# A change to a kernel

A Trainium2 kernel in Tile. Each change is traced through the code before it is run; then its result is given, and at the end why.

## The inputs

From the reference program:

~~~python
D_MODEL = 2048
BATCH = 1
SEQ = 512
DEPTH = 1
N_HEADS = 16
QK_NOPE_DIM = 128
QK_ROPE_DIM = 64
QK_HEAD_DIM = QK_NOPE_DIM + QK_ROPE_DIM
V_HEAD_DIM = 128
Q_LORA_RANK = 512
KV_LORA_RANK = 512
ROPE_THETA = 10000.0
Q_BLOCK = 128
POOL_WINDOWS = (2, 4, 8, 16)
POOL_GROUPS = 4
POOL_GROUP_DIM = D_MODEL // 8
POOL_WIDTH = POOL_GROUPS * POOL_GROUP_DIM
N_BRANCHES = 2
D_FF = (8 * D_MODEL + 3 * 256 - 1) // (3 * 256) * 256
EPS = 1e-6
IN_SPLITS = (Q_LORA_RANK, KV_LORA_RANK, QK_ROPE_DIM, POOL_WIDTH, N_BRANCHES * D_MODEL)
D_IN = sum(IN_SPLITS)
kernel_name = "hybrid_pool_mla_gated_block"
_drawn_inputs = setup_inputs
def setup_inputs(seed: int = 0) -> dict:
    key = jax.random.key(seed)
    ks = jax.random.split(key, 24)
    def w(k, shape, fan_in):
        return jax.random.normal(k, shape, jnp.float32) * fan_in ** -0.5
    def gain(k, shape):
        return 1.0 + 0.02 * jax.random.normal(k, shape, jnp.float32)
    L = DEPTH
    return {
        "x": jax.random.normal(ks[0], (BATCH, SEQ, D_MODEL), jnp.float32),
        "positions": jnp.broadcast_to(jnp.arange(SEQ, dtype=jnp.int32), (BATCH, SEQ)),
        "attn_norm_g": gain(ks[1], (L, D_MODEL)),
        "w_in": w(ks[2], (L, D_MODEL, D_IN), D_MODEL),
        "b_gate": 0.02 * jax.random.normal(ks[3], (L, N_BRANCHES * D_MODEL), jnp.float32),
        "q_a_norm_g": gain(ks[4], (L, Q_LORA_RANK)),
        "w_q_b": w(ks[5], (L, Q_LORA_RANK, N_HEADS * QK_HEAD_DIM), Q_LORA_RANK),
        "kv_a_norm_g": gain(ks[6], (L, KV_LORA_RANK)),
        "w_kv_b": w(ks[7], (L, KV_LORA_RANK, N_HEADS * (QK_NOPE_DIM + V_HEAD_DIM)), KV_LORA_RANK),
        "q_norm_g": gain(ks[8], (L, QK_HEAD_DIM)),
        "k_norm_g": gain(ks[9], (L, QK_HEAD_DIM)),
        "w_attn_o": w(ks[10], (L, N_HEADS * V_HEAD_DIM, D_MODEL), N_HEADS * V_HEAD_DIM),
        "w_pool_grp": w(ks[11], (L, POOL_GROUPS, POOL_GROUP_DIM, POOL_GROUP_DIM), POOL_GROUP_DIM),
        "pool_scale": gain(ks[12], (L, POOL_GROUPS, POOL_GROUP_DIM)),
        "w_pool_o": w(ks[13], (L, POOL_WIDTH, D_MODEL), POOL_WIDTH),
        "w_out": w(ks[14], (L, D_MODEL, D_MODEL), D_MODEL),
        "ffn_norm_g": gain(ks[15], (L, D_MODEL)),
        "w_ffn_gate": w(ks[16], (L, D_MODEL, D_FF), D_MODEL),
        "w_ffn_up": w(ks[17], (L, D_MODEL, D_FF), D_MODEL),
        "w_ffn_down": w(ks[18], (L, D_FF, D_MODEL), D_FF),
    }
def setup_inputs(seed=0):
    import zlib
    import numpy as np
    out = dict(_drawn_inputs(seed))
    spreads = {}
    factors = {'attn_norm_g': 5.137,
     'b_gate': 8.0,
     'q_a_norm_g': 23.265,
     'kv_a_norm_g': 23.655,
     'q_norm_g': 21.419,
     'k_norm_g': 22.076,
     'pool_scale': 16.274,
     'ffn_norm_g': 14.948}
    for name, (base, spread) in spreads.items():
        noise = np.random.default_rng([zlib.crc32(name.encode()), seed]).standard_normal(out[name].shape)
        drawn = base * np.exp(spread * noise) if base else spread * noise
        out[name] = __import__('jax').numpy.asarray(drawn.astype(out[name].dtype))
    for name, factor in factors.items():
        out[name] = (out[name] * factor).astype(out[name].dtype)
    return out
~~~

## The kernel

This version passes the check below. Parts that the changes do not touch are left out, as marked.

~~~python
import math
from contextlib import ExitStack
import concourse.bass as bass
import concourse.tile as tile
from concourse import mybir
from concourse._compat import with_exitstack
F32 = mybir.dt.float32
F32R = mybir.dt.float32r
I32 = mybir.dt.int32
AF = mybir.ActivationFunctionType
ALU = mybir.AluOpType
AX = mybir.AxisListType
S = 512
NT = S // 128
D = 2048
KT = D // 128
# ... lines 17 to 19 left out
FT = D_FF // 128
# ... lines 21 to 27 left out
RAW_BUFS, WSP_BUFS = 3, 5
WS_BUFS = 4
WARM = 8
FILLS = (2, 1, 2, 1, 2, 1, 1, 6)
class Unit:
    def __init__(self, ap, n, piece):
        self.ap, self.n = ap, n
        self.pieces = [Piece(self, o, piece) for o in range(0, n, piece)]
        self.ready = False
class Piece:
    def __init__(self, unit, off, n):
        self.unit, self.off, self.n = unit, off, n
        self.first, self.last = None, -1
        self.beside = False
# ... lines 42 to 45 left out
class Step:
    def __init__(self, run, i):
        self.run, self.first, self.last, self.unit = run, i, -1, None
class Program:
    def __init__(self):
        self.items, self.pieces, self.before, self.after = [], [], {}, {}
    def item(self, run, pieces=(), post=(), pre=()):
        i = len(self.items)
        self.items.append(run)
        for p in pieces:
            if not isinstance(p, Piece):
                self.pieces.append(Step(p, i))
                continue
            if p.first is None:
                p.first = i
                self.pieces.append(p)
            p.last = i
        for d, f in post:
            self.after.setdefault(i + d, []).append(f)
        for d, f in pre:
            self.before.setdefault(max(0, i - d), []).append(f)
    def emit(self, load, split, start):
        units = list(dict.fromkeys(p.unit for p in self.pieces if p.unit))
        place = {u: n for n, u in enumerate(units)}
        nu = npc = cur = 0
        def load_next():
            nonlocal nu
            load(units[nu])
            nu += 1
        start(load_next)
        for i, run in enumerate(self.items):
            for f in self.before.get(i, ()):
                f()
            while npc < len(self.pieces):
                p = self.pieces[npc]
                if p.unit:
                    cur = place[p.unit]
                while nu < len(units) and nu < cur + RAW_BUFS:
                    load_next()
                if p.first > i and sum(q.last >= i for q in self.pieces[max(0, npc - 64):npc]) >= WSP_BUFS:
                    break
                split(p) if p.unit else p.run()
                npc += 1
            run()
            for f in self.after.get(i, ()):
                f()
        for i in sorted(k for k in self.after if k >= len(self.items)):
            for f in self.after[i]:
                f()
@with_exitstack
def hybrid_block(ctx, tc, xT, pos, wcq, wckv, wkr, wu, wgp0, wgp, wga, wga3, wgrp, wpo, wq, wkv, wao, wo,
# ... lines 97 to 99 left out
    ctx.enter_context(tc.manual_schedule(engines={mybir.EngineType.PE}))
    const = ctx.enter_context(tc.tile_pool(name="const", bufs=1))
    slots = ctx.enter_context(tc.tile_pool(name="slots", bufs=36))
    dram = ctx.enter_context(tc.tile_pool(name="dram", bufs=1, space=bass.MemoryType.DRAM))
    psum = ctx.enter_context(tc.tile_pool(name="psum", bufs=2, space=bass.MemoryType.PSUM))
    phase = ExitStack()
    keep_ctx = ExitStack()
    keep = keep_ctx.enter_context(tc.tile_pool(name="keep", bufs=1))
    stage = phase.enter_context(tc.tile_pool(name="stage", bufs=1))
    work = phase.enter_context(tc.tile_pool(name="work", bufs=1))
    SETS = ("aacc", "bbcd")
    BANKS = {"a": 2, "b": 2, "c": 3, "d": 1}
    def slot(dt=F32, name="s"):
        return slots.tile([128, 2, 512], dt, name=name, tag="s")
    def ps(tag):
        return psum.tile([128, 512], F32, name="ps" + tag, tag=tag, bufs=BANKS[tag])
# ... lines 116 to 125 stand in the diff
            tag = f"k{ntag[0]}"
        return const.tile(shape, F32, name=tag, tag=tag, bufs=bufs)
    def split(hi, lo, src, scale=None):
        if scale is None:
            act.copy(out=hi, in_=src)
            dve.tensor_tensor(out=lo, in0=src, in1=hi.bitcast(F32), op=ALU.subtract)
        else:
            act.activation(out=hi, in_=src, func=AF.Copy, scale=scale)
            dve.scalar_tensor_tensor(out=lo, in0=src, scalar=scale, in1=hi.bitcast(F32),
                                     op0=ALU.mult, op1=ALU.subtract)
    def load_unit(u):
        if u.ready:
            return
        u.raw = stage.tile([128, 1024], F32, name="raw", tag="raw", bufs=RAW_BUFS)
        r = u.raw[:, :u.n]
        nc.sync.dma_start(r, u.ap.rearrange("p a n -> p (a n)"))
    def split_piece(p):
        if p.unit.ready:
            return
        p.t = stage.tile([128, 2, 512], F32R, name="wsp", tag="wsp", bufs=WSP_BUFS)
        raw = p.unit.raw[:, p.off:p.off + p.n]
        if p.beside:
            v = p.t.rearrange("p a (n d) -> p (a n) d", d=128)
            split(v[:, :, 0:64], v[:, :, 64:128], raw.rearrange("p (n d) -> p n d", d=64))
        else:
            split(p.t[:, 0, :p.n], p.t[:, 1, :p.n], raw)
# ... lines 152 to 154 left out
    prog = Program()
    def gemm(units, rhs, tags, post, pre=(), hooks=None, nm=4, last=False, ahead=None, tail=None):
# ... lines 157 to 161 left out
        def step(ks, ms):
            def run():
                if ks[0] == 0 and not acc:
                    acc.extend(ps(t) for t in tags[:nm])
# ... lines 166 to 172 left out
        for k in range(nk - tail):
            if hooks and k in hooks:
                hooks[k]()
            prog.item(step([k], range(nm)), ([lambda k=k: ahead(k)] if ahead else []) + [pieces[k]], (), pre(k) if callable(pre) else pre if k == 0 else ())
        ks = list(range(nk - tail, nk))
        lead = pre(nk - 1) if callable(pre) else ()
        if last:
            for m in range(nm):
                prog.item(step(ks, [m]), [pieces[k] for k in ks], [(0, lambda m=m: post(acc, m))], lead)
        else:
            prog.item(step(ks, range(nm)), ([lambda: ahead(nk - 1)] if ahead else []) + [pieces[k] for k in ks],
                      [(0, lambda: [post(acc, m) for m in range(nm)])], lead)
    def column(units, rhs, tag, post, pre=()):
# ... lines 186 to 189 left out
        def step(j):
            def run():
                if j == 0:
                    acc.append(ps(tag))
# ... lines 194 to 201 left out
        return [lambda j=j: prog.item(step(j), [pieces[j]], [(0, lambda: post(acc[0]))] if j == n - 1 else (),
# ... lines 203 to 210 left out
    posi = const.tile([128, NT], I32, name="posi")
# ... lines 212 to 219 left out
    def rsqrt(o, in_):
        pool.tensor_tensor(out=o, in0=in_, in1=mhalf[:, :o.free_size()], op=ALU.pow)
    def token_sums(o, acc, tag):
        box = []
        def run():
            box.append(ps(tag))
            for t in range(NT):
                pe.matmul(box[0][:, 2 * t:2 * t + 2], acc[:, t * 128:(t + 1) * 128], ones[:, 0:2],
                          start=True, stop=True)
        def post():
            dve.tensor_copy(o, box[0][:, 0:2 * NT].rearrange("p (t two) -> p t two", two=2)[:, :, 0])
        return run, post
    def token_bc(o, v, tag, make=None):
        dg = [None]
        def prepare():
            dg[0] = make() if make else tmp()
            for t in range(NT):
                dve.tensor_scalar(out=dg[0][:, t * 128:(t + 1) * 128], in0=ident, scalar1=v[:, t:t + 1],
                                  scalar2=None, op0=ALU.mult)
        def run():
            p = ps(tag)
            pe.matmul(p, ones, dg[0], start=True, stop=True)
            dve.tensor_copy(o, p)
        return prepare, run
    def mean_square(s, n):
        dve.tensor_scalar(out=s, in0=s, scalar1=1.0 / n, scalar2=EPS, op0=ALU.mult, op1=ALU.add)
    def square_sum(acc, src, first):
        if first:
            act.activation(out=acc, in_=src, func=AF.Square)
        else:
            sq = tmp()
            act.activation(out=sq, in_=src, func=AF.Square)
            dve.tensor_tensor(out=acc, in0=acc, in1=sq, op=ALU.add)
    HK = KT // 2
    LO, HI = slice(0, 256), slice(256, 512)
    class Run:
        def __init__(self):
            self.loads, self.steps, self.extra = [], [], {}
        def macro(self, m):
            n = len(self.loads)
            self.loads.extend((m, x) for x in LOADS)
            for i in m.order:
                self.steps.append((m, i, n + NEED[i]))
        def plain(self, m):
            for u in range(m.nu):
                self.loads.append((m, u))
                self.steps.append((m, u, len(self.loads)))
        def spread(self, first, count, work):
            for n, f in enumerate(work):
                self.extra.setdefault(first + n * count // len(work), []).append(f)
        def load_to(self, n):
            while self.nload < min(len(self.loads), n):
                m, x = self.loads[self.nload]
                m.load(x)
                self.nload += 1
# ... lines 275 to 281 stand in the diff
                    nprep += 1
                m.product(i)
                late, deferred[:] = deferred[:], []
                m.post(i)
                for f in self.extra.get(n, []) + late:
                    f()
            for f in deferred:
                f()
            deferred.clear()
    T = {}
    class Operands:
        def __init__(self, key, j, top, bot, temp, skip=()):
            self.skip = skip
            self.T, self.j, self.t, self.b, self.temp = T.setdefault(key, {}), j, top, bot, temp
        def difference(self):
            self.d = self.temp("d")
            dve.tensor_tensor(out=self.d[:, :, LO], in0=self.t[:, :, HI], in1=self.t[:, :, LO], op=ALU.subtract)
        def sums(self):
            t, b, d = self.t, self.b, self.d
            dve.tensor_tensor(out=d[:, :, HI], in0=b[:, :, HI], in1=d[:, :, LO], op=ALU.subtract)
            dve.tensor_tensor(out=d[:, :, LO], in0=t[:, :, HI], in1=b[:, :, HI], op=ALU.subtract)
            dve.tensor_tensor(out=b[:, :, LO], in0=b[:, :, LO], in1=d[:, :, HI], op=ALU.subtract)
        def part(self, i):
            x, c = {1: (self.t, LO), 5: (self.d, LO), 2: (self.b, LO),
                    6: (self.d, HI), 7: (self.d, LO), 3: (self.b, HI), 4: (self.b, LO)}[i]
            r = slot(F32R, "T")
            split(r[:, :, LO], r[:, :, HI], x[:, :, c])
            self.T[i, self.j] = r
        def steps(self):
            return [self.difference] + [lambda i=i: self.part(i) for i in (1, 5, 2) if i not in self.skip] + [self.sums] + \
# ... lines 312 to 325 stand in the diff
    acts = {}
    def load_acts(dst, f):
        pool.dma_start(dst, F_d[f])
    def load_act(f):
        r = acts[f] = slot(F32R, "ff")
        load_acts(r[:, 1, :].bitcast(F32), f)
    def split_act(f):
        r = acts[f]
        split(r[:, 0, :], r[:, 1, :], r[:, 1, :].bitcast(F32))
    deferred = []
    class Macro:
# ... lines 337 to 343 stand in the diff
                return self.blocks(b, a).rearrange("p a n -> p (a n)")
            first, second = {"s1": ((2, 1), (2, 2)), "s3": ((1, 1), (2, 1))}.get(name) or ((int(name[0]), int(name[1])), None)
            nc.sync.dma_start(r, part(*first))
            if second:
                pool.dma_start(r, part(*second), accum_op=ALU.add)
            self.raw[name] = r
        def prepare(self, i):
            raw = self.raw
            if i == 6:
                dve.tensor_tensor(out=raw["11"], in0=raw["s1"], in1=raw["11"], op=ALU.add)
            elif i == 3:
                dve.tensor_tensor(out=raw["12"], in0=raw["12"], in1=raw["11"], op=ALU.add)
            src = raw[{1: "11", 6: "11", 2: "12", 7: "s3", 5: "s1", 4: "22", 3: "12"}[i]]
            self.s[i] = split_unit(src, i in self.early)
        def operand(self, i, k):
            return T[self.key][i, k // 2][:, k % 2, :].rearrange("p (a n) -> p a n", a=2)
        def product(self, i):
            first = i in (1, 5)
            if first:
                self.ps[i] = ps("a" if i == 1 else "d")
            o = self.ps[{2: 1, 7: 6, 4: 6}.get(i, i)]
# ... lines 365 to 372 left out
        def fold(self, o, bank):
            u = fast[0].tile([128, 256], F32, name="u", tag="u", bufs=2)
            act.copy(out=u, in_=bank[:, HI])
            dve.tensor_tensor(out=o, in0=bank[:, LO], in1=u, op=ALU.add)
        def post(self, i):
            if i == 1:
                self.ps[6] = ps("b")
                act.activation(out=self.ps[6], in_=self.ps[1], func=AF.Copy, scale=-1.0)
            elif i == 5:
                self.p5 = fast[0].tile([128, 512], F32, name="p5", tag="p5", bufs=1)
                act.copy(out=self.p5, in_=self.ps[5])
            elif i == 6:
                self.ps[3] = ps("c")
                act.activation(out=self.ps[3], in_=self.ps[6], func=AF.Copy, scale=-1.0)
# ... lines 387 to 398 stand in the diff
            self.done(i, self.gu if i in (2, 3, 4) else None)
    fast = [None]
    def wide(name):
        return fast[0].tile([128, 2, 512], F32, name=name, tag="w", bufs=1)
    def split_unit(src, early=False):
        if early:
            h, l = (slot(F32R, "ws0").rearrange("p a n -> p (a n)") for _ in range(2))
        else:
            r = fast[0].tile([128, 2, 1024], F32R, name="ws", tag="ws", bufs=depth[0])
# ... lines 408 to 410 left out
    class Gates(Macro):
        def __init__(self, half, w, m, m0):
            super().__init__("h", lambda b, a: w[m + b - 1, a - 1])
            self.half, self.m, self.m0 = half, m, m + m0
        def operand(self, i, k):
            if i <= 3:
                return hT[k + (HK if i > 1 else 0)][:, :, HI if i == 3 else LO]
            return super().operand(i, k)
        def done(self, i, g):
            for a in {3: (0,), 4: (1,)}.get(i, ()):
                m = self.m0 + a
                dve.tensor_tensor(out=g[:, a, :], in0=g[:, a, :], in1=inv_bc, op=ALU.mult)
                def last(a=a, m=m):
                    act.activation(out=g[:, a, :], in_=g[:, a, :], func=AF.Sigmoid, bias=vcol(V_BG + 16 * self.half + m))
                    nc.sync.dma_start(G_d[self.half][m], g[:, a, :])
                deferred.append(last)
    class GateUp(Macro):
        def __init__(self, f):
            super().__init__("x", lambda b, a: (wg, wup)[b - 1][f, a - 1], f == 0, (1, 5) if f == 0 else (), ("12", "s3") if f == 0 else ())
            self.f = f
        def done(self, i, g):
            if i == 3:
                dve.tensor_tensor(out=g[:, 0, :], in0=g[:, 0, :], in1=inv2_bc, op=ALU.mult)
            elif i == 4:
                act.activation(out=g[:, 0, :], in_=g[:, 0, :], func=AF.Silu)
                def last():
                    dve.tensor_tensor(out=g[:, 1, :], in0=g[:, 0, :], in1=g[:, 1, :], op=ALU.mult)
                    nc.sync.dma_start(F_d[self.f], g[:, 1, :])
# ... lines 439 to 445 stand in the diff
                self.x = raw_tile(True).rearrange("p (a n) -> p a n", a=2)
                nc.sync.dma_start(self.x, X2_d[2 * self.j:2 * self.j + 2].rearrange("a p n -> p a n"))
            for a, c in {2: ((0, LO),), 3: ((0, HI), (1, HI)), 4: ((1, LO),)}.get(i, ()):
                dve.tensor_tensor(out=g[:, a, c], in0=g[:, a, c], in1=inv2_bc[:, c], op=ALU.mult)
                if self.last:
                    dve.tensor_tensor(out=g[:, a, c], in0=g[:, a, c], in1=self.x[:, a, c], op=ALU.add)
            k = 2 * self.j
            if i == 4 and not self.last:
                deferred.append(lambda: pool.dma_start(X2_d[k:k + 2].rearrange("a p n -> p a n"), g, accum_op=ALU.add))
            elif i == 4:
                nc.sync.dma_start(out[k + 1], g[:, 1, :])
            elif i == 3 and self.last:
                nc.sync.dma_start(out[k], g[:, 0, :])
    class Plain:
        def __init__(self, w, j, f0, nu, tags):
            self.w, self.j, self.f0, self.nu, self.tags = w, j, f0, nu, tags
            self.raw, self.s, self.acc = {}, {}, []
        def load(self, u):
            r = raw_tile()
            nc.sync.dma_start(r, self.w[self.j, u].rearrange("p a n -> p (a n)"))
            self.raw[u] = r
        def prepare(self, u):
            self.s[u] = split_unit(self.raw[u])
        def product(self, u):
            if not u:
                self.acc = [ps(t) for t in self.tags]
# ... lines 472 to 477 left out
        def post(self, u):
            if u < self.nu - 1:
                return
            for a in range(2):
                o = fast[0].tile([128, 2, 512], F32, name="gu", tag="gu", bufs=2)
# ... lines 483 to 485 left out
                deferred.append(lambda o=o, k=k: pool.dma_start(X2_d[k:k + 2].rearrange("a p n -> p a n"), o, accum_op=ALU.add))
# ... lines 487 to 522 left out
    invx, invx2, t4 = small([128, NT]), small([128, NT]), small([128, NT])
    inv_bc = small([128, 512], tag="bc")
    s_q, s_kv = small([128, NT]), small([128, NT])
    def x_factor():
        run, post = token_sums(t4, xacc, "b")
        def after():
            post()
            mean_square(t4, D)
            rsqrt(invx, t4)
            dve.tensor_tensor(out=invx2, in0=invx, in1=invx, op=ALU.mult)
        prog.item(run, (), [(0, after)])
    bc_prepare, bc_run = token_bc(inv_bc, invx, "b")
    def low_rank_factor(s, ssq, tag):
        run, post = token_sums(s, ssq, tag)
        r = small([128, NT])
        def after():
            post()
            dve.tensor_tensor(out=s, in0=s, in1=invx2, op=ALU.mult)
            mean_square(s, 512)
            rsqrt(r, s)
            dve.tensor_tensor(out=s, in0=r, in1=invx, op=ALU.mult)
        prog.item(run, (), [(0, after)])
    def start(load_next):
        act.copy(out=mhalf[:, 0:1], in_=mhalf[:, 0:1])
        pw = ps("b")
# ... lines 548 to 559 left out
    gemm([wcq[0, 0][:, 0:1], wcq[0, 0][:, 1:2]] + units_of(wcq, 0, 8)[1:], h_of, SETS[0],
         low_rank_post(cq, lrsq[:, 0, :], V_GQA), ahead=make_h,
         hooks={k: (lambda k=k: prog.item(lambda: square_sum(xacc, xk[k - 1], k == 1))) for k in range(1, KT - 1)})
    prog.item(lambda: [square_sum(xacc, xk[k], False) for k in (KT - 2, KT - 1)])
    kr0 = slot()[:, 0, 0:256].rearrange("p (t d) -> p t d", d=64)
    kss = small([128, NT])
# ... lines 566 to 569 left out
    def kr_transpose():
        p = ps("b")
        for t in range(NT):
            pe.transpose(p[:, t * 128:(t + 1) * 128], krT[0][:, t * 128:(t + 1) * 128], ident)
        for t in range(NT):
            act.activation(out=kr0[:, t, :], in_=p[:, t * 128:t * 128 + 64], func=AF.Copy, scale=invx[:, t:t + 1])
            dve.scalar_tensor_tensor(out=kr0[:, t, :], in0=p[:, t * 128 + 64:(t + 1) * 128], scalar=invx[:, t:t + 1],
                                     in1=kr0[:, t, :], op0=ALU.mult, op1=ALU.add)
# ... lines 578 to 580 left out
    def pool_post(g2):
        def post(acc, m):
# ... lines 583 to 590 left out
            for m, u in enumerate(us):
# ... lines 592 to 594 left out
                while step < WINDOWS[g]:
                    b = tmp(528)
                    dve.memset(b[:, 0:16], 0.0)
                    dve.tensor_tensor(out=b[:, 16:528], in0=a[:, 16:528], in1=a[:, 16 - step:528 - step], op=ALU.add)
# ... lines 599 to 601 left out
                dve.scalar_tensor_tensor(out=pl[:, 16:], in0=a[:, 32:528], scalar=1.0 / WINDOWS[g],
                                         in1=u[:, 32:528], op0=ALU.mult, op1=ALU.subtract)
                dve.tensor_tensor(out=pl[:, 0:16], in0=a[:, 16:32], in1=cnt[:, g, :], op=ALU.mult)
                dve.tensor_tensor(out=pl[:, 0:16], in0=pl[:, 0:16], in1=u[:, 16:32], op=ALU.subtract)
# ... lines 606 to 617 left out
    for p in kr_pieces:
        p.beside = True
    def kr_step(j):
        def run():
            if j == 0:
                kr_acc.append(ps("a"))
# ... lines 624 to 633 left out
    for j in range(2):
        prog.item(kr_step(j), [kr_pieces[j]], [(0, lambda: kr_post(kr_acc[0]))] if j else ())
# ... lines 636 to 646 left out
    def x_work(j):
        fs = [lambda: x_fetch(j), lambda: x_scale(j)]
        fs += [lambda n=n: xops[j].steps()[n]() for n in range(6)]
        return fs
    def spaced(fs, at):
        return {k: (lambda f=f: prog.item(f)) for k, f in zip(at, fs)}
    gemm(units_of(wu, 0, 8), h_of, SETS[0], pool_post(0), hooks={
        1: x_factor,
        3: lambda: low_rank_factor(s_q, lrsq[:, 0, :], "b"),
        5: lambda: prog.item(bc_prepare),
        7: lambda: prog.item(bc_run),
        8: lambda: prog.item(lambda: rope_tables()),
        9: lambda: prog.item(kr_transpose)})
    gemm(units_of(wu, 1, 8), h_of, SETS[1], pool_post(1), hooks=spaced(x_work(0), (1, 4, 6, 8, 10, 12, 13, 14)))
    groups = {6: lambda: group_product(0, "bb"), 8: lambda: group_product(1, "bb"), 11: lambda: group_product(2, "bb"),
              14: lambda: group_product(3, "bb")}
    gemm(units_of(wckv, 0, 8), h_of, SETS[0], low_rank_post(ckv, lrsq[:, 1, :], V_GKVA), hooks=groups)
# ... lines 664 to 666 left out
    def gate_post(half, j):
        def post(acc, m):
            g = tmp()
            dve.tensor_tensor(out=g, in0=acc[m], in1=inv_bc, op=ALU.mult)
            act.activation(out=g, in_=g, func=AF.Sigmoid, bias=vcol(V_BG + 16 * half + 4 * j + m))
            nc.sync.dma_start(G_d[half][4 * j + m], g)
        return post
    tabq, tabk_ = keep.tile([128, NT, 128], F32, name="tabq", tag="tabq", bufs=1), []
    posf = small([128, NT])
    kr = keep.tile([128, NT, 64], F32, name="kr", tag="kr", bufs=1)
    def rope_registers():
        regs = [sl[:, a, c * 128:(c + 1) * 128] for sl in (slot() for _ in range(4)) for a in range(2) for c in range(4)]
        idx = [0]
        def rt():
            idx[0] += 1
            return regs[idx[0] % len(regs)].rearrange("p (t d) -> p t d", d=32)
        def ts(in0, s1, op0, s2=None, op1=None):
            o = rt()
            if op1 is None:
# ... lines 686 to 689 left out
        def tt(a, b, op):
            o = rt()
            dve.tensor_tensor(out=o, in0=a, in1=b, op=op)
            return o
        def stt(a, s, b, op0, op1):
            o = rt()
            dve.scalar_tensor_tensor(out=o, in0=a, scalar=s, in1=b, op0=op0, op1=op1)
            return o
        def rnd(a, unit):
            m = 1.5 * 2.0 ** 23 * unit
            r = ts(a, m, ALU.add)
            return ts(r, m, ALU.subtract)
        return rt, ts, tt, stt, rnd
    def rope_tables():
        rt, ts, tt, stt, rnd = rope_registers()
        dve.tensor_copy(posf, posi)
        ang = rt()
        for t in range(NT):
# ... lines 708 to 710 left out
        rest = ang
        for unit_log in (20, 9, -2):
            unit = 2.0 ** unit_log
            d = rnd(rest, unit)
            rest = tt(rest, d, ALU.subtract)
# ... lines 716 to 719 left out
            pa = tt(pa, pa_r, ALU.subtract)
            fa = pa if fa is None else tt(fa, pa, ALU.add)
            pb = ts(n, cb, ALU.mult)
            fb = pb if fb is None else tt(fb, pb, ALU.add)
            fc = ts(n, cc, ALU.mult) if fc is None else stt(n, cc, fc, ALU.mult, ALU.add)
        fc = stt(rest, inv2pi, fc, ALU.mult, ALU.add)
        qa = rnd(fa, 0.25)
        fa = tt(fa, qa, ALU.subtract)
        qb = rnd(fb, 0.25)
        fb = tt(fb, qb, ALU.subtract)
        quad = tt(qa, qb, ALU.add)
        fs = tt(fa, fb, ALU.add)
        qs = rnd(fs, 0.25)
        fs = tt(fs, qs, ALU.subtract)
        quad = tt(quad, qs, ALU.add)
        r = tt(fs, fc, ALU.add)
        quad = tt(quad, rnd(quad, 1.0), ALU.subtract)
        quad = ts(quad, 4.0, ALU.mult)
        aj = tt(quad, ts(quad, -1.0, ALU.mult), ALU.max)
        cj = ts(aj, -1.0, ALU.mult, 1.0, ALU.add)
        sj = tt(quad, ts(aj, -1.0, ALU.mult, 2.0, ALU.add), ALU.mult)
        th = ts(r, 2.0 * math.pi, ALU.mult)
        x2 = tt(th, th, ALU.mult)
        sn = ts(x2, 1.0 / 362880, ALU.mult, -1.0 / 5040, ALU.add)
        sn = stt(sn, 1.0, x2, ALU.mult, ALU.mult)
        for cf in (1.0 / 120, -1.0 / 6):
            sn = stt(sn, cf, x2, ALU.add, ALU.mult)
        sn = stt(sn, 1.0, th, ALU.add, ALU.mult)
        cs = ts(x2, -1.0 / 3628800, ALU.mult, 1.0 / 40320, ALU.add)
        cs = tt(cs, x2, ALU.mult)
        for cf in (-1.0 / 720, 1.0 / 24, -0.5):
            cs = stt(cs, cf, x2, ALU.add, ALU.mult)
        cs = ts(cs, 1.0, ALU.add)
        cosv = tt(tt(cj, cs, ALU.mult), tt(sj, sn, ALU.mult), ALU.subtract)
        sinv = tt(tt(sj, cs, ALU.mult), tt(cj, sn, ALU.mult), ALU.add)
        tabk_.append(slot()[:, 0, :].rearrange("p (t d) -> p t d", d=128))
        for i, tab in enumerate((tabq, tabk_[0])):
            for t in range(NT):
# ... lines 758 to 762 left out
    def rope(o, src, tab, n):
# ... lines 764 to 770 left out
        dve.tensor_tensor(out=o, in0=o, in1=b, op=ALU.add)
    nA, nB, nC = (small([128, NT, 4]) for _ in range(3))
    junk = []
    def norm_terms():
        junk.append(tmp())
        for t in range(NT):
            rope(kr[:, t:t + 1, :], kr0[:, t:t + 1, :], tabk_[0][:, t, :], 1)
        for c in range(4):
# ... lines 779 to 784 left out
            else:
                dve.tensor_copy(nC[:, :, c], s)
                dve.tensor_scalar(out=nB[:, :, c], in0=kss, scalar1=1.0 / QK, scalar2=EPS, op0=ALU.mult, op1=ALU.add)
    class Pair:
        def __init__(self, p):
            self.p = p
            self.wq = [x for u in range(2) for x in Unit(wq[p, u], 768, 384).pieces]
            self.wk = Unit(wkv[p, 0], 1024, 512).pieces
            self.wv = Unit(wkv[p, 1], 1024, 512).pieces
            self.tq, self.tk = {}, {}
            self.st = {}
    def heads(ap):
        return ap.rearrange("p (n d) -> p n d", n=2)
    def norm_chain(P, rows, c0):
        ss, inv, scl = (x[:, rows, c0:c0 + 2] for x in (P.ss, P.inv, P.scl))
        pool.tensor_tensor(out=ss, in0=ss, in1=nA[:, rows, c0:c0 + 2], op=ALU.mult)
        pool.tensor_tensor(out=ss, in0=ss, in1=nB[:, rows, c0:c0 + 2], op=ALU.add)
# ... lines 802 to 804 left out
    def q_item(P, t):
        tok = slice(t * 128, (t + 1) * 128)
        box = []
        def run():
            box.append(ps("a"))
# ... lines 810 to 812 left out
        def post():
            if t == 0:
                P.ss, P.inv, P.scl = (small([128, NT, 4], bufs=2, tag=n) for n in ("ss", "inv", "scl"))
            b3 = heads(box[0][:, 0:384])
# ... lines 817 to 819 left out
            dve.tensor_copy(heads(P.tq[t]), b3[:, :, 0:128])
            for h in range(2):
                act.activation(out=junk[0][:, 0:192], in_=b3[:, h, :], func=AF.Square, accum_out=P.ss[:, t, h:h + 1])
            rope(heads(P.qr[:, t, :]), b3[:, :, 128:192], tabq[:, t, :], 2)
            if t == NT - 1:
                norm_chain(P, slice(0, NT), 0)
        prog.item(run, P.wq, [(0, post)])
    def tr_item(P, t, src, c):
        tok = slice(t * 128, (t + 1) * 128)
        box = []
        def run():
            box.append(ps("c"))
            for j in range(2):
                pe.transpose(box[0][:, j * 128:(j + 1) * 128], src[t][:, j * 128:(j + 1) * 128], ident)
        def post():
            if t == 0 and c == 0:
                P.Nh, P.Nl = [slot(F32R, "Qh"), None], [slot(F32R, "Ql"), None]
            elif t == 0:
                P.Nh[1], P.Nl[1] = slot(F32R, "Kh"), slot(F32R, "Kl")
            split(P.Nh[c][:, :, tok], P.Nl[c][:, :, tok], heads(box[0][:, 0:256]), vcol(V_GQ + c))
        prog.item(run, (), [(0, post)])
    def rope_item(P, c):
        box = []
        def run():
            box.append(ps("c"))
            src = P.kr if c else P.qr
            for t in range(NT):
                pe.transpose(box[0][:, t * 128:(t + 1) * 128], src[:, t, :], ident)
        def post():
            b = box[0]
            lo, hi = slice(0, 64), slice(64, 128)
            r = slot(F32R, "R")
            act.copy(out=r[lo, 0, :], in_=b[lo])
            act.copy(out=r[hi, 1, :], in_=b[hi])
            if c == 0:
                P.QR = r
                dve.tensor_tensor(out=r[hi, 0, :], in0=b[lo], in1=r[lo, 0, :].bitcast(F32), op=ALU.subtract)
# ... lines 857 to 863 stand in the diff
                act.copy(out=r[lo, 1, :], in_=b[hi])
        prog.item(run, (), [(0, post)])
    def k_item(P, t):
        tok = slice(t * 128, (t + 1) * 128)
        box = []
        def run():
            box.append(ps("a"))
            for k in range(4):
                w, c = P.wk[k // 2], slice(k % 2 * 256, (k % 2 + 1) * 256)
                mm3(box[0][:, 0:256], ckv[k][:, 0, tok], ckv[k][:, 1, tok], w.h(c), w.l(c), k == 0, k == 3)
# ... lines 874 to 887 left out
        prog.item(run, P.wk, [(0, post), (2, post1)])
    def v_item(P, t):
        tok = slice(t * 128, (t + 1) * 128)
        box = []
        def run():
            box.append(ps("a"))
# ... lines 894 to 900 left out
        prog.item(run, P.wv, [(0, post)])
    def s_item(P, h, i):
# ... lines 903 to 906 left out
        def run():
            s = ps("b")
# ... lines 909 to 911 left out
            pe.matmul(s[:, :w], P.QR[hp, h, q], P.KL[hp, :w], start=False, stop=True)
        def post():
            s = box[0]
            st = small([128, 4], bufs=6, tag="st")
            box.append(st)
            dve.tensor_tensor(out=s[:, q], in0=s[:, q], in1=mask, op=ALU.add)
# ... lines 918 to 930 left out
        prog.item(run, (), [(0, post), (1, post1), (2, post2)])
    def tp_item(P, h, i):
        q = slice(i * 128, (i + 1) * 128)
        box = []
        def run():
            box.append(ps("c"))
# ... lines 937 to 945 left out
        prog.item(run, (), [(0, post)])
    def pv_item(P, h):
        dc = slice(h * 128, (h + 1) * 128)
        box = []
        def run():
            box.append(ps("a"))
            for j in range(NT):
                c = slice(j * 128, 512)
                mm3(box[0][:, c], P.vh[:, j, dc], P.vl[:, j, dc], P.PT[0][j // 2][:, j % 2, c],
                    P.PT[1][j // 2][:, j % 2, c], j == 0, j == NT - 1)
# ... lines 956 to 959 left out
        prog.item(run, (), [(0, post)])
# ... lines 961 to 979 left out
    hooks = {k: (lambda fs=fs: prog.item(lambda: [f() for f in fs])) for k, fs in plan.items() if fs}
    def then(f, g):
        def run():
            f()
            prog.item(g)
# ... lines 985 to 990 left out
    hooks[3] = with_factor(hooks[3])
    hooks[7] = then(hooks[7], norm_terms)
    gates = [Gates(half, w, m, m0) for half, w, m0 in ((0, wgp, 4), (1, wga, 0)) for m in range(0, 12, 2)]
    gates[0].early = (1,)
    nraw[0], depth[0] = 1, 3
    def first_gate():
        gates[0].load("11")
        gates[0].load("s1")
        gates[0].prepare(1)
    hooks[14] = then(hooks[14], first_gate)
    gemm(units_of(wgp0, 0, 8), h_of, SETS[1], gate_post(0, 0), hooks=hooks)
    prog.emit(load_unit, split_piece, start)
    phase.close()
    phase = ExitStack()
    fast[0] = phase.enter_context(tc.tile_pool(name="fastg", bufs=1, reuse_waits="tile"))
    E = mybir.EngineType
    phase.enter_context(tc.manual_schedule(engines={E.PE, E.Activation, E.DVE}))
    run = Run()
# ... lines 1009 to 1011 left out
    def ready_load(u):
        u.raw = slot(F32, "raw3").rearrange("p a n -> p (a n)")
        nc.sync.dma_start(u.raw, u.ap.rearrange("p a n -> p (a n)"))
    def ready_split(p):
        p.t = slot(F32R, "wsp3")
        split(p.t[:, 0, :], p.t[:, 1, :], p.unit.raw[:, p.off:p.off + p.n])
        p.unit.ready = True
    n = len(run.steps)
    run.extra.update({n - 6: [lambda: [ready_load(u) for u in units3[:2]]], n - 5: [lambda: fetch_back(cq)],
                      n - 4: [lambda: ready_split(units3[0].pieces[0])], n - 3: [lambda: ready_split(units3[0].pieces[1])],
                      n - 2: [lambda: [ready_split(p) for p in units3[1].pieces]]})
# ... lines 1023 to 1028 stand in the diff
    prog = Program()
    junk[:] = []
    P0 = Pair(0)
    head_items = []
    for t in range(4):
        head_items.append([lambda t=t: q_item(P0, t)])
        if t:
            head_items[-1].append(lambda t=t: tr_item(P0, t - 1, P0.tq, 0))
    head_items.append([lambda: tr_item(P0, 3, P0.tq, 0), lambda: k_item(P0, 0), lambda: rope_item(P0, 0)])
    for t in range(1, 4):
# ... lines 1039 to 1050 left out
    hooks = {3 + i: (lambda fs=fs: run_all(fs)) for i, fs in enumerate(head_items)}
    hooks[1] = lambda: prog.item(lambda: fetch_back(ckv))
    head_items[6].append(lambda: prog.item(lambda: fetch_back(zs)))
    gemm(units3, h_of, SETS[1], gate_post(1, 3), hooks=hooks)
# ... lines 1055 to 1062 left out
    for p in range(NPAIR):
        nxt = Pair(p + 1) if p + 1 < NPAIR else None
        left = 2 * FILLS[p]
        for tok in ROUND:
            if tok == "V1":
                if prev is not None:
                    pv_item(prev, 1)
            elif tok[0] == "S":
                s_item(cur, int(tok[1]), int(tok[2]))
            elif tok[0] == "T":
                tp_item(cur, int(tok[1]), int(tok[2]))
            elif tok == "V0":
                pv_item(cur, 0)
            elif tok[0] == "R":
                if nxt is not None:
                    rope_item(nxt, "qk".index(tok[1]))
            elif tok == "f" or nxt is None:
# ... lines 1080 to 1082 left out
            elif tok[0] == "q":
                q_item(nxt, int(tok[1]))
            elif tok[0] == "k":
                k_item(nxt, int(tok[1]))
            elif tok[0] == "v":
                v_item(nxt, int(tok[1]))
            elif tok[1] == "q":
                tr_item(nxt, int(tok[2]), nxt.tq, 0)
            else:
                tr_item(nxt, int(tok[2]), nxt.tk, 1)
        prev, cur = cur, nxt
# ... lines 1094 to 1099 stand in the diff
        nc.sync.dma_start(a_raw[k], A_d[2 * k:2 * k + 2].rearrange("a p n -> p a n"))
    def make_a(k):
        if k % 2 == 0:
            for kk in range(0 if k == 0 else k // 2 + 3, min(k // 2 + 4, 8)):
                load_a(kk)
        s2 = slot(F32R, "aT")
        split(s2[:, 0, :], s2[:, 1, :], a_raw[k // 2][:, k % 2, :])
        aT[k] = s2
    mixT = {}
    for j in range(4):
# ... lines 1110 to 1115 left out
        def post(acc, m, j=j, pgs=pgs):
            pg = pgs[m]
            dve.tensor_tensor(out=pg[:, 1, :], in0=acc[m], in1=pg[:, 1, :], op=ALU.mult)
            dve.tensor_tensor(out=pg[:, 0, :], in0=pg[:, 0, :], in1=pg[:, 1, :], op=ALU.add)
# ... lines 1120 to 1133 left out
    macros = [GateUp(f) for f in range(FT)]
    rest = []
    for j in range(4):
# ... lines 1137 to 1145 left out
        def post(acc, m, j=j, x2=x2, tiles=tiles, later=later):
            xm, xs = x2[m // 2][:, m % 2, :], tmp()
            dve.tensor_tensor(out=xs, in0=acc[m], in1=xm, op=ALU.add)
            dve.tensor_scalar(out=xm, in0=xs, scalar1=vcol(V_G2 + tiles[m]), scalar2=None, op0=ALU.mult)
            pool.dma_start(X2_d[tiles[m]], xs)
            if j < 3:
                square_sum(xacc2[0], xs, j == 0 and m == 0)
                if m == 3:
                    later.extend(Operands("x", j, x2[0], x2[1], slot_temp).steps())
                return
            if m == 0:
                later.append(Operands("x", j, x2[0], x2[1], slot_temp))
            o = later[0]
            if m == 1:
                o.difference()
                o.part(1)
                o.part(5)
# ... lines 1163 to 1169 stand in the diff
                for f in steps[:n]:
                    f()
                del steps[:n]
            return lambda: prog.item(run)
        hooks = {}
        if j:
            hooks = {k: hook(before, 2) for k in (range(2, 14, 2) if j < 3 else range(4, 9))}
# ... lines 1177 to 1183 stand in the diff
    inv2, t42 = small([128, NT]), small([128, NT])
    prog.emit(load_unit, split_piece, restart)
    phase.close()
    keep_ctx.close()
    phase = ExitStack()
    fast[0] = phase.enter_context(tc.tile_pool(name="fast", bufs=1, reuse_waits="tile"))
    phase.enter_context(tc.manual_schedule(engines={E.PE, E.Activation, E.DVE}))
    sums_run, sums_post = token_sums(t42, xacc2[0], "a")
    bc2_prepare, bc2_run = token_bc(inv2_bc, inv2, "a", lambda: fast[0].tile([128, 512], F32, name="dg", tag="gu", bufs=2))
    def operand_work(key, f0):
        os = [Operands(key, j, None, None, wide) for j in range(4)]
        def fetch(j):
            o = os[j]
            o.t, o.b = slot(F32, "t"), slot(F32, "b")
            for a in range(2):
                load_acts(o.t[:, a, :], f0 + 2 * j + a)
                load_acts(o.b[:, a, :], f0 + 8 + 2 * j + a)
        r = []
        for j, o in enumerate(os):
            w = o.steps()
            if j < 3:
                w.insert(5, lambda j=j: fetch(j + 1))
            r += w
        return [lambda: fetch(0)], r
# ... lines 1208 to 1215 stand in the diff
        run.spread(n - 6, 2, [lambda f=f: load_act(f) for f in range(f0, f0 + 6)])
        run.spread(n - 3, 4, [lambda f=f: split_act(f) for f in range(f0, f0 + 6)])
        for j in range(4):
            run.plain(Plain(wdp[c], j, f0, 3, SETS[j % 2]))
        ahead, work = operand_work(c, f0 + 6)
        run.spread(n - 1, 1, ahead)
# ... lines 1222 to 1228 stand in the diff
    pi = Fraction(314159265358979323846264338327950288419716939937510582097494459, 10 ** 62)
    f = Fraction(2) ** k / (2 * pi)
    f -= round(f)
    a = Fraction(round(f * 2 ** 12), 2 ** 12)
    b = Fraction(round((f - a) * 2 ** 24), 2 ** 24)
    return float(a), float(b), float(f - a - b)
def kernel(x, positions, attn_norm_g, w_in, b_gate, q_a_norm_g, w_q_b, kv_a_norm_g, w_kv_b,
           q_norm_g, k_norm_g, w_attn_o, w_pool_grp, pool_scale, w_pool_o, w_out,
           ffn_norm_g, w_ffn_gate, w_ffn_up, w_ffn_down):
# ... lines 1238 to 1249 left out
    ins["pos"] = np.ascontiguousarray(positions[0].reshape(NT, 128).T)
# ... lines 1251 to 1265 left out
    ins["wo"] = tiled(np.ascontiguousarray(np.asarray(w_out)[0].reshape(D, KT, 128)[:, order]).reshape(D, D))
    ins["wg"] = columns(np.asarray(w_ffn_gate)[0])
    ins["wup"] = columns(np.asarray(w_ffn_up)[0])
    wd = np.asarray(w_ffn_down)[0].reshape(2, HT * 128, D)
# ... lines 1270 to 1291 left out
    return np.ascontiguousarray(np.asarray(got).reshape(D, S).T).reshape(1, S, D)
~~~

## The check

Each version is built for the chip and then run in the instruction-level simulator with its race detector on. The run must end, and the outputs must be finite and agree with the reference within bounds. A version can fail by a data race, a semaphore race, a deadlock, NaN or inf, wrong values, a read of memory that it has not written, or a refusal by the build. The simulator fills memory that was never written with NaN and refuses most reads of bytes that still belong to an earlier tile. Tile gives a tile its slot at its first write; tiles of one tag take their slots in the order in which the code first writes them, while other ready work may be reordered; a deadlock over slots is found when the kernel is built. The race detector takes semaphore waits and drains, with what follows from them, as order. Queue order serves between TensorE's matmuls and transposes, except in the row-tile case below; on another engine it does not order a compute instruction's write after an earlier compute instruction's read, whatever the distance. It also counts as data races, when nothing orders them, two engines on one PSUM bank and 32-partition quadrant, reads included; two matmuls from different row tiles of one tiling mode into one bank and quadrant; and two Pool instructions in which different Q7 cores both read or both write the same 16 partitions, the cores being counted from each operand's start partition. A wait on an engine's compute instruction covers its earlier compute instructions. Most reads of SBUF or PSUM bytes last written under another tensor's name are refused, padding included.

## Change 1, to the kernel above

~~~diff
--- before.py
+++ after.py
@@ -116,10 +116,10 @@
     def tmp(w=512):
         return work.tile([128, 528], F32, name="tmp", tag="tmp", bufs=6)[:, :w]
     def pair_tile():
-        return work.tile([128, 256], F32, name="pt", tag="pt", bufs=2)
+        return head_pool[0].tile([128, 256], F32, name="pt", tag="pt", bufs=2)
     def rope_tile():
-        return work.tile([128, NT, 128], F32, name="rt", tag="rt", bufs=2)
-    ntag = [0]
+        return head_pool[0].tile([128, NT, 128], F32, name="rt", tag="rt", bufs=2)
+    ntag, head_pool = [0], [None]
     def small(shape, bufs=1, tag=None):
         if tag is None:
             ntag[0] += 1
@@ -275,7 +275,7 @@
         def emit(self, lead, nload=0, nprep=0):
             self.nload = nload
             for n, (m, i, _) in enumerate(self.steps):
-                while nprep < min(len(self.steps), n + min(lead, n + 1) + 1):
+                while nprep < min(len(self.steps), n + (2 if n < 4 else lead) + 1):
                     mm, ii, need = self.steps[nprep]
                     self.load_to(need + 3)
                     mm.prepare(ii)
@@ -312,14 +312,14 @@
                 [lambda i=i: self.part(i) for i in (6, 7, 3, 4) if i not in self.skip]
     def slot_temp(name):
         return slot(F32, name)
-    ORDER, FIRST = (1, 5, 6, 2, 7, 3, 4), (1, 5, 2, 6, 7, 3, 4)
+    ORDER, FIRST = (1, 5, 6, 2, 7, 3, 4), (1, 5, 2, 6, 3, 7, 4)
     LOADS = ("11", "s1", "12", "s3", "22")
     NEED = {1: 1, 5: 2, 6: 2, 2: 3, 7: 4, 3: 4, 4: 5}
-    depth, nraw = [WS_BUFS], [0]
+    depth, nraw, beside = [WS_BUFS], [0], [None]
     def raw_tile(spare=False):
         nraw[0] += 1
         if spare:
-            return fast[0].tile([128, 1024], F32, name="spare", tag="spare", bufs=2)
+            return beside[0].tile([128, 1024], F32, name="spare", tag="spare", bufs=2)
         if depth[0] < WS_BUFS and nraw[0] % 7 >= 4:
             return fast[0].tile([128, 1024], F32, name="raw", tag="raw", bufs=3)
         return slot(F32, "raw").rearrange("p a n -> p (a n)")
@@ -337,7 +337,7 @@
         def __init__(self, key, blocks, first=False, early=(), spare=()):
             self.key, self.blocks, self.early, self.spare = key, blocks, early, spare
             self.order = FIRST if first else ORDER
-            self.raw, self.s, self.ps = {}, {}, {}
+            self.raw, self.s, self.ps, self.w = {}, {}, {}, None
         def load(self, name):
             r = raw_tile(name in self.spare)
             def part(b, a):
@@ -387,12 +387,18 @@
             elif i == 2:
                 self.gu = fast[0].tile([128, 2, 512], F32, name="gu", tag="gu", bufs=2)
                 self.fold(self.gu[:, 0, LO], self.ps[1])
-            elif i == 7:
-                self.w = wide("w")
-                dve.tensor_tensor(out=self.w[:, 1, :], in0=self.ps[6], in1=self.p5, op=ALU.add)
-            elif i == 3:
+            elif i in (7, 3):
+                half = self.w is None
+                if half:
+                    self.w = wide("w")
                 w = self.w
-                dve.tensor_tensor(out=w[:, 0, :], in0=self.ps[3], in1=self.p5, op=ALU.subtract)
+                if i == 7:
+                    dve.tensor_tensor(out=w[:, 1, :], in0=self.ps[6], in1=self.p5, op=ALU.add)
+                else:
+                    dve.tensor_tensor(out=w[:, 0, :], in0=self.ps[3], in1=self.p5, op=ALU.subtract)
+                if half:
+                    return
+                i = 3
                 dve.tensor_tensor(out=self.gu[:, :, HI], in0=w[:, :, LO], in1=w[:, :, HI], op=ALU.add)
             else:
                 self.fold(self.gu[:, 1, LO], self.ps[6])
@@ -439,7 +445,7 @@
                 deferred.append(last)
     class Down(Macro):
         def __init__(self, key, w, j, last):
-            super().__init__(key, lambda b, a: w[2 * j + b - 1, a - 1], j == 0)
+            super().__init__(key, lambda b, a: w[2 * j + b - 1, a - 1])
             self.j, self.last = j, last
         def done(self, i, g):
             if i == 1 and self.last:
@@ -857,7 +863,7 @@
                 dve.tensor_tensor(out=r[lo, 1, :], in0=b[hi], in1=r[hi, 1, :].bitcast(F32), op=ALU.subtract)
             else:
                 P.KR = r
-                P.KL = work.tile([128, 512], F32R, name="kl", tag="kl", bufs=2)
+                P.KL = head_pool[0].tile([128, 512], F32R, name="kl", tag="kl", bufs=2)
                 dve.tensor_tensor(out=P.KL[lo], in0=b[lo], in1=r[lo, 0, :].bitcast(F32), op=ALU.subtract)
                 dve.tensor_tensor(out=P.KL[hi], in0=b[hi], in1=r[hi, 1, :].bitcast(F32), op=ALU.subtract)
                 act.copy(out=r[hi, 0, :], in_=b[lo])
@@ -1023,6 +1029,8 @@
     run.emit(2, 2, 1)
     phase.close()
     phase = ExitStack()
+    heads_ctx = ExitStack()
+    head_pool[0] = heads_ctx.enter_context(tc.tile_pool(name="heads", bufs=1, side="right", reuse_waits="tile"))
     stage = phase.enter_context(tc.tile_pool(name="stage1", bufs=1, reuse_waits="tile"))
     work = phase.enter_context(tc.tile_pool(name="work1", bufs=1, reuse_waits="tile"))
     depth[0] = WS_BUFS
@@ -1094,6 +1102,10 @@
     while nfill[0] < len(fill):
         fill_step()
     pv_item(prev, 1)
+    def change_pools():
+        heads_ctx.close()
+        beside[0] = ctx.enter_context(tc.tile_pool(name="beside", bufs=1, side="right", reuse_waits="tile"))
+    prog.item(change_pools)
     aT, a_raw = {}, {}
     def load_a(k):
         a_raw[k] = slot(F32, "ar")
@@ -1163,7 +1175,7 @@
             if m == 3:
                 o.part(2)
                 o.sums()
-                rest.extend(lambda i=i: o.part(i) for i in (6, 7, 3, 4))
+                rest.extend(lambda i=i: o.part(i) for i in (6, 3, 7, 4))
             square_sum(xacc2[0], xs, False)
         def hook(steps, n):
             def run():
@@ -1177,7 +1189,7 @@
         if j == 3:
             hooks[9] = lambda: prog.item(lambda: macros[0].load("11"))
             hooks[10] = lambda: prog.item(lambda: [macros[0].load("s1"), macros[0].prepare(1)])
-            hooks[11] = lambda: prog.item(lambda: macros[0].prepare(5))
+            hooks[11] = lambda: prog.item(lambda: [macros[0].prepare(5), macros[0].load("12"), macros[0].load("s3")])
         before = later
         gemm(units_of(wo, j, 8), lambda k: mixT[k], SETS[j % 2], post, pre=[(0, fetch)], hooks=hooks, last=j == 3, tail=4 if j == 3 else None)
     inv2_bc = small([128, 512], tag="bc")
@@ -1208,8 +1220,8 @@
     run = Run()
     for m in macros:
         run.macro(m)
-    run.extra.update({0: [rest[0]], 1: rest[1:], 2: [sums_run, sums_post, lambda: mean_square(t42, D), lambda: rsqrt(inv2, t42)],
-                  3: [bc2_prepare], 4: [bc2_run]})
+    run.extra.update({0: [rest[0]], 1: [rest[1], sums_run, sums_post, lambda: mean_square(t42, D), lambda: rsqrt(inv2, t42)],
+                  2: [rest[2], bc2_prepare], 3: [bc2_run, rest[3]]})
     for c in range(2):
         f0 = HT * c
         n = len(run.steps)
@@ -1222,7 +1234,7 @@
         run.spread(n + 1, 11, work)
         for j in range(8):
             run.macro(Down(c, wds[c], j, c == 1))
-    run.emit(3, 2, 2)
+    run.emit(3, 4, 2)
     phase.close()
 def _turns(k):
     from fractions import Fraction
~~~

### Trace

1. The hunks in diff order.
- `pair_tile`/`rope_tile` move to `head_pool[0]` (tags pt, rt), which starts as None.
- `Run.emit`: look-ahead is 2 while n < 4, then `lead`.
- `FIRST` becomes 1,5,2,6,3,7,4. `raw_tile(True)` draws from `beside[0]`.
- `Macro` gains `self.w = None`; `post` takes 7 and 3 in either order (tag w, banks b and c).
- `Down` always uses `ORDER`.
- `P.KL` moves to the heads pool.
- Pool "heads" opens on the right side. Item `change_pools` closes it and opens "beside".
- `rest` order becomes 6,3,7,4.
- Hook 11 also loads "12" and "s3".
- Extras 0 to 4 are packed into 0 to 3; the last emit has nload 4.

2. Is `head_pool[0]` ever None at a call? It is set after the gates phase. Printed users: `P.KL` in `rope_item`, reached only through Pair items, and `P0` is made after the pool opens. `norm_terms` runs in the first phase and calls `rope`, whose temporaries are in lines left out. `q_item` and `k_item` also have left-out lines, where `P.tq` and `P.tk` (2x128 wide, the size of pt) and `P.qr` and `P.kr` (the size of rt) are made. No printed line makes `rope` use either helper; this stays a small residual.

3. Can a head tile be touched after `heads_ctx.close()`? `change_pools` is an item after `pv_item(prev, 1)`. `Program.emit` runs items in order, and delayed posts reach only i+2. The last `s_item` reads `P.KL` in its own `run`, and `P.QR` is a slot. `tr_item` and `rope_item` read pt and rt in `run`, before the last S items. For an `s_item` with posts at +1 and +2, the posts work on the score bank, a `tmp` tile of the work pool and small tiles. Early runs through `pieces` cover weight splits and `ahead` steps, none of which draws on pt, rt or kl. Every head access is therefore traced before the close.

4. Who gets the bytes next? heads holds pt 2x1024, rt 2x2048, kl 2x2048 = 10240 bytes. beside holds spare 2x4096 = 8192 bytes. Both stand on the right, with `reuse_waits="tile"`, so the DMA into spare waits for the old accessors. The left-side stack (keep, stage1, work1, later fast) is untouched by the close. beside is in `ctx`, entered last, and exits after the final `phase.close()`. heads takes over what work1 held, and beside takes over what fast held, so the totals do not rise.

5. Is beside open at first use? `macros[0].load("12")` comes from hook 11 of the j = 3 gemm, after `change_pools`. The later spare user is `Down.done(1)` when last; its two bufs were freed by prepares 3 and 7 of macro 0. Load "s3" writes by sync DMA and then adds by a pool DMA into the same tile, which Tile orders. The LOADS order is 11, s1, 12, s3, so four loads are done and nload = 4 matches. Prepares 1 and 5 are done, so nprep = 2 matches.

6. Look-ahead by hand, gates phase (depth 3, start nload 2, nprep 1). n=0: the limit is 3, so steps 1 (i=5) and 2 (i=6) are prepared; both have need 2, hence load_to(5), as the old n=0 did. n=1: limit 4. n=2: limit 5, same as old. ws tiles at n=1 are steps 1,2,3, three of three. Prepare 6 overwrites raw "11" after the early split of it; that split is earlier on ACT and DVE and Tile orders the write behind it.

7. Final phase (ws bufs 4). n=0: limit 3, step 2 (i=2), load_to(6): "22" and the next macro's "11". n=1: limit 4. n=2: 5. n=3: 6. n=4: 8, holding steps 4,5,6,7: four tiles, four bufs. Middle n: n to n+3, again four. At the end, len(steps) caps it.

8. Does the earlier load at n=0 lock the 36 slots? Live: T for j=0..2 is 21, T for j=3 parts 1,5,2 is 3, b and d 2, ws0 4, raw "11" and "s1" 2: 32, perhaps one more for `xacc2`. Two loads give 34 or 35 and part 6 gives at most 36. Part 3 after step 1 takes a slot freed by product 1, which freed two, or by product 5. All these releases lie earlier in the manual order of PE, ACT and DVE, so no cycle forms.

9. Is every operand split before its product? In the FIRST order part 6 is emitted in extra 0, product 6 is step 3; part 3 in extra 1, product step 4; part 7 in extra 2, product step 5; part 4 in extra 3, product step 6. All read `o.b` or `o.d` after `sums`. On weights: prepare 2 splits raw "12" before prepare 3 changes it, and prepare 6 changes "11" before prepare 3 adds it. The values hold.

10. The sums under both orders. `ps[3]` is seeded at post 6 with -ps[6], before product 7 adds to `ps[6]`, so the seed is the same either way. Product 3 adds to bank c, product 7 to b. FIRST: post(3) writes w[:,0] = ps3 - p5 and returns; post(7) writes w[:,1] = ps6 + p5, then gu HI, with i = 3, so `done(3, gu)` runs once. ORDER: 7 returns, 3 finishes. The skipped `done(7)` did nothing in Gates, GateUp or Down. Product 4 adds to ps[6] only after w[:,1] read it, guarded by Tile's tracking on that bank. DVE reads one PSUM input per instruction, with p5 in SBUF.

11. Written bits: seeds in b and c rely on bits left set by earlier TensorE writes, as the Trainium skill (PSUM) states that ACT writes do not set them. The number and order of tag b and c allocations are unchanged, and product 7 or 3 does not start a group. `sums_run` clears only an "a" bank; tag a is still drawn in the order ps1, box, bc, then ps1 of macro 1, which starts itself.

12. `sums_run` at step 1: ps[1] holds one "a" bank, box the other. bc2 at step 3: box is released by `sums_post`, and ps[1] by the fold at step 2. `dg` takes the second gu buf at step 2 after post(2) took the first; macro 1's gu comes at step 10 in order. `inv2_bc` is written at step 3; its first read is `done(3)` at step 5. The rsqrt on Pool feeding DVE gets a wait across engines.

13. `Down` j=0 in ORDER: `spread(n+1, 11, work)` ends at step n+11; the first Down product is n+12. All parts exist, and load demand at prefetch is base+5 rather than base+6. The tag w user `d` ends before the first Down `wide("w")`.

14. The riskiest new access is the DMA into the spare tile over the closed heads bytes; it is closed by `change_pools` standing behind every head reader with tile waits. The three-before-seven order is closed by the seed at post 6. What remains open is the left-out body of `rope`. A pass is expected.

Verdict before the run: it passes the check (chance of passing: 85 in 100).

### Result

The version passed the check. It also gave the right result on a Trainium2 chip.

## Why change 1 passed

A near version was refused by the build:

~~~text
ValueError: Not enough space for pool "fastg" with 52 kb per partition, max_allocated=0 in MemoryType.SB. There was 44.96875 kb per partition left
  Pool allocated at kernel.py:1011
  line 1298, in kernel: hybrid_block(tc, *args, out)
~~~

From that version to this one:

~~~diff
--- before.py
+++ after.py
@@ -117,8 +117,8 @@
         return work.tile([128, 528], F32, name="tmp", tag="tmp", bufs=6)[:, :w]
     def pair_tile():
-        return keep.tile([128, 256], F32, name="pt", tag="pt", bufs=2)
+        return head_pool[0].tile([128, 256], F32, name="pt", tag="pt", bufs=2)
     def rope_tile():
-        return keep.tile([128, NT, 128], F32, name="rt", tag="rt", bufs=2)
-    ntag = [0]
+        return head_pool[0].tile([128, NT, 128], F32, name="rt", tag="rt", bufs=2)
+    ntag, head_pool = [0], [None]
     def small(shape, bufs=1, tag=None):
         if tag is None:
@@ -864,5 +864,5 @@
             else:
                 P.KR = r
-                P.KL = keep.tile([128, 512], F32R, name="kl", tag="kl", bufs=2)
+                P.KL = head_pool[0].tile([128, 512], F32R, name="kl", tag="kl", bufs=2)
                 dve.tensor_tensor(out=P.KL[lo], in0=b[lo], in1=r[lo, 0, :].bitcast(F32), op=ALU.subtract)
                 dve.tensor_tensor(out=P.KL[hi], in0=b[hi], in1=r[hi, 1, :].bitcast(F32), op=ALU.subtract)
@@ -1030,4 +1030,6 @@
     phase.close()
     phase = ExitStack()
+    heads_ctx = ExitStack()
+    head_pool[0] = heads_ctx.enter_context(tc.tile_pool(name="heads", bufs=1, side="right", reuse_waits="tile"))
     stage = phase.enter_context(tc.tile_pool(name="stage1", bufs=1, reuse_waits="tile"))
     work = phase.enter_context(tc.tile_pool(name="work1", bufs=1, reuse_waits="tile"))
@@ -1102,6 +1104,6 @@
     pv_item(prev, 1)
     def change_pools():
-        keep_ctx.close()
-        beside[0] = ctx.enter_context(tc.tile_pool(name="beside", bufs=1, reuse_waits="tile"))
+        heads_ctx.close()
+        beside[0] = ctx.enter_context(tc.tile_pool(name="beside", bufs=1, side="right", reuse_waits="tile"))
     prog.item(change_pools)
     aT, a_raw = {}, {}
@@ -1195,4 +1197,5 @@
     prog.emit(load_unit, split_piece, restart)
     phase.close()
+    keep_ctx.close()
     phase = ExitStack()
     fast[0] = phase.enter_context(tc.tile_pool(name="fast", bufs=1, reuse_waits="tile"))
~~~

The place that could most easily have broken is where the head tiles live while the gates phase runs. `pt`, `rt` and `kl` take 2 x 1024 + 2 x 2048 + 2 x 2048 = 10240 bytes, 10 KiB per partition. The near version drew them from `keep`, which opens before the first phase and is still open when "fastg" opens.

The message says "fastg" needs 52 kb: `ws` 24, `raw` 12, `gu` 8, `w` 4, `u` 2, `p5` 2. It says 44.96875 kb was left, so 7.03125 kb was missing. Taking the 10 KiB out of `keep` would give 54.96875 kb by arithmetic, 2.96875 kb to spare. The deciding rule, a pool must fit beside every pool still open, comes from the message.

`head_pool[0] = heads_ctx.enter_context(...)` stands after the `phase.close()` that ends "fastg", so the 10 KiB and the 52 kb never coexist. Before change 1 the head tiles came from `work`, which for the heads is the pool "work1", opened only after "fastg" has closed, so they did not coexist with it either.

Later, `change_pools` stands behind the printed head readers and gives the right side to "beside", 8 KiB. `side="right"` lets that pool be exchanged while "stage1" and "work1" are still open. What `keep_ctx.close()` inside `change_pools` would do by itself is not run.

The trace in hindsight. The forecast was right. Steps 3 and 4 decided it: every printed head access precedes `heads_ctx.close()`, and the recount gives 10240 and 8192 bytes. Step 4 compared "heads" with `work1` and "beside" with `fast`, but never asked what is open beside "fastg", the limit the near version hit. Step 10 closed the other real risk, post 3 before post 7.

Step 2 left the body of `rope` and the creation of `P.tq` and `P.qr` to left-out lines; the pass shows that no helper met a `None` pool. Step 3 described the later score posts without their printed lines. Step 8 guessed at one slot for `xacc2`; the build found no slot deadlock.

To carry over. When tiles move to another pool, list every pool open at the same time as the new owner over its whole life, including phases that never use the tiles, and add up the tightest one in bytes.
